# A change to a kernel

A Trainium2 kernel in raw Bass. Each change is traced through the code before it is run; then its result is given, and at the end why.

## The inputs

From the reference program:

~~~python
D_MODEL = 2048
BATCH = 1
SEQ = 256
DEPTH = 1
CHUNK = 64
EPS = 1e-6
D_LRU = 1024
LRU_BLOCKS = 16
LRU_BLOCK = D_LRU // LRU_BLOCKS
CONV_W = 4
LRU_C = 8.0
N_HEADS = 16
N_KV = 4
Q_PER_KV = N_HEADS // N_KV
HEAD_DIM = 64
D_ATTN = N_HEADS * HEAD_DIM
D_KV = N_KV * HEAD_DIM
WINDOW = 128
WIN_CHUNKS = WINDOW // CHUNK
ROT_DIM = HEAD_DIM // 4
ROPE_THETA = 500000.0
D_IN = 2 * D_LRU + D_ATTN + 2 * D_KV
D_MIX = D_LRU + D_ATTN
N_GROUPS = 4
EXPERTS_PER_GROUP = 8
N_EXPERTS = N_GROUPS * EXPERTS_PER_GROUP
TOP_K = 2
D_EXPERT = 512
D_PLE = 256
kernel_name = "hymba_rglru_swa_hiermoe_block"
F32 = jnp.float32
NEG = -1e30
_drawn_inputs = setup_inputs
def setup_inputs(seed: int = 0) -> dict:
    key = jax.random.key(seed)
    ks = iter(jax.random.split(key, 40))
    nrm = lambda shape, scale: jax.random.normal(next(ks), shape, F32) * scale
    gain = lambda shape: 1.0 + 0.02 * jax.random.normal(next(ks), shape, F32)
    a0 = jax.random.uniform(next(ks), (DEPTH, D_LRU), F32, 0.9, 0.999)
    return {
        "x": nrm((BATCH, SEQ, D_MODEL), 1.0),
        "p": nrm((DEPTH, BATCH, SEQ, D_PLE), 1.0),
        "positions": jnp.broadcast_to(jnp.arange(SEQ, dtype=jnp.int32), (BATCH, SEQ)),
        "g_mix": gain((DEPTH, D_MODEL)),
        "w_in": nrm((DEPTH, D_MODEL, D_IN), D_MODEL ** -0.5),
        "conv_w": nrm((DEPTH, CONV_W, D_LRU), CONV_W ** -0.5),
        "conv_b": nrm((DEPTH, D_LRU), 0.01),
        "w_a": nrm((DEPTH, LRU_BLOCKS, LRU_BLOCK, LRU_BLOCK), LRU_BLOCK ** -0.5),
        "b_a": nrm((DEPTH, D_LRU), 0.01),
        "w_i": nrm((DEPTH, LRU_BLOCKS, LRU_BLOCK, LRU_BLOCK), LRU_BLOCK ** -0.5),
        "b_i": nrm((DEPTH, D_LRU), 0.01),
        "lam": jnp.log(a0) - jnp.log1p(-a0),
        "g_q": gain((DEPTH, HEAD_DIM)),
        "g_k": gain((DEPTH, HEAD_DIM)),
        "sinks": nrm((DEPTH, N_HEADS), 0.5),
        "g_out_lru": gain((DEPTH, D_LRU)),
        "g_out_attn": gain((DEPTH, D_ATTN)),
        "w_out": nrm((DEPTH, D_MIX, D_MODEL), D_MIX ** -0.5),
        "g_moe": gain((DEPTH, D_MODEL)),
        "w_rg": nrm((DEPTH, D_MODEL, N_GROUPS), D_MODEL ** -0.5),
        "b_rg": nrm((DEPTH, N_GROUPS), 0.01),
        "w_re": nrm((DEPTH, D_MODEL, N_EXPERTS), D_MODEL ** -0.5),
        "b_re": nrm((DEPTH, N_EXPERTS), 0.01),
        "w1": nrm((DEPTH, N_EXPERTS, D_MODEL, D_EXPERT), D_MODEL ** -0.5),
        "w3": nrm((DEPTH, N_EXPERTS, D_MODEL, D_EXPERT), D_MODEL ** -0.5),
        "w2": nrm((DEPTH, N_EXPERTS, D_EXPERT, D_MODEL), D_EXPERT ** -0.5),
        "w_ple": nrm((DEPTH, D_PLE, D_MODEL), D_PLE ** -0.5),
        "g_ple": gain((DEPTH, D_MODEL)),
        "g_pg": gain((DEPTH, D_MODEL)),
        "w_pg": nrm((DEPTH, D_MODEL, D_MODEL), D_MODEL ** -0.5),
        "b_pg": nrm((DEPTH, D_MODEL), 0.01),
    }
def setup_inputs(seed=0):
    import zlib
    import numpy as np
    out = dict(_drawn_inputs(seed))
    spreads = {}
    factors = {'b_a': 29.883,
     'b_i': 8.0,
     'g_k': 2.997,
     'sinks': 42.88,
     'g_out_lru': 12.336,
     'g_out_attn': 11.025,
     'b_rg': 26.94,
     'b_re': 42.716,
     'g_ple': 138.18,
     'g_pg': 67.175,
     'b_pg': 136.864,
     'g_moe': 6.461}
    for name, (base, spread) in spreads.items():
        noise = np.random.default_rng([zlib.crc32(name.encode()), seed]).standard_normal(out[name].shape)
        drawn = base * np.exp(spread * noise) if base else spread * noise
        out[name] = __import__('jax').numpy.asarray(drawn.astype(out[name].dtype))
    for name, factor in factors.items():
        out[name] = (out[name] * factor).astype(out[name].dtype)
    return out
~~~

## The kernel

This version passes the check below. Parts that the changes do not touch are left out, as marked.

~~~python
import math
from contextlib import ExitStack
import numpy as np
import concourse.bass as bass
from concourse import mybir
P = 128
ALU = mybir.AluOpType
ACT = mybir.ActivationFunctionType
F32 = mybir.dt.float32
I32 = mybir.dt.int32
AX = mybir.AxisListType.X
T, D = 256, 2048
# ... lines 13 to 16 left out
D_LRU, CB = 1024, 8
# ... lines 18 to 21 left out
HALF = ROT // 2
THETA = 500000.0
GROUPS, PER_GROUP = 4, 8
NE = GROUPS * PER_GROUP
# ... lines 26 to 29 left out
NL = GROUPS + NE
RING = 12
CH = 2048
WIN_GROUPS = (4, 5, 6, 0, 1, 2, 3)
WIN_CHUNKS = 4 * len(WIN_GROUPS)
BLOCKS_FROM = 4 * 3
WOUT_B = WIN_CHUNKS
WOUT_A = WIN_CHUNKS + 8
FRONT_CHUNKS = WIN_CHUNKS + 16
EXPERT_CHUNKS = 12
ROUND_CHUNKS = NE * EXPERT_CHUNKS
QUAD = 4
QUADS = NE // QUAD
# ... lines 43 to 49 left out
OPEN = NE - FULL
# ... lines 51 to 63 left out
TWO_PI_3 = math.floor((2 * math.pi - TWO_PI_1 - TWO_PI_2) * 2 ** 27) / 2 ** 27
TWO_PI_4 = 2 * math.pi - TWO_PI_1 - TWO_PI_2 - TWO_PI_3
ROUND_MAGIC = 1.5 * 2 ** 23
PI_BELOW = 3.1415925
# ... lines 68 to 74 stand in the diff
PRODUCTS = 7
STEPS = 14
PAIRS_OF_OUT = 3
ADDED = STEPS * (1 + PAIRS_OF_OUT)
IN_BANKS = (4, 5, 6, 7, 2, 3, 4)
MADE_IN = 8
# ... lines 81 to 123 left out
        after, uses = free[place]
# ... lines 125 to 128 left out
def build(nc, x, p, positions, g_mix, w_in, conv_w, conv_b, w_a, b_a, w_i, b_i, lam, g_q, g_k, sinks,
          g_out_lru, g_out_attn, w_out, g_moe, w_rg, b_rg, w_re, b_re, w1, w3, w2,
          w_ple, g_ple, g_pg, w_pg, b_pg, out):
    with ExitStack() as ctx:
# ... lines 133 to 150 left out
        idx = sb("idx", [P, NE])
# ... lines 152 to 160 left out
        sp = sb("sp", [P, 6, CB])
        trig = sb("trig", [P, 2, NT, HALF])
# ... lines 163 to 171 left out
        xl = part(0, CB * (T + 3), CB, T + 3)
        xl_flat = part(0, CB * T, CB, T)
        xc = part(2072, CB * T, CB, T)
        t1 = part(4120, CB * T, CB, T)
        t2 = part(6168, CB * T, CB, T)
        gt = part(8216, CB * T, CB, T)
# ... lines 178 to 191 left out
        angles = part(14000, 6 * NT * HALF, 6, NT, HALF)
# ... lines 193 to 196 left out
        bd = hs_flat[:, 0:2048].rearrange("p (w c j) -> p w c j", w=2, c=CB)
        S = [part(4120, HEADS * P, HEADS, P), part(6168, HEADS * P, HEADS, P)]
        qT = hs_flat[:, 2048:4096].rearrange("p (j t) -> p j t", j=CB)
        PT = hs_flat[:, 2048:4096].rearrange("p (h q) -> p h q", h=HEADS)
        yT = hs_flat[:, 2048:4096].rearrange("p (c t) -> p c t", c=CB)
# ... lines 202 to 211 left out
        before = part(14592, P)
        ones = part(14720, P)
# ... lines 214 to 218 left out
        route = part(2624, 640, 10, NT, NE)
# ... lines 220 to 222 left out
        rankm = sb("rankm", [P, NT, NE + QUAD])
        comb = sb("comb", [P, NT, NE])
# ... lines 225 to 235 left out
        ps = ctx.enter_context(nc.psum_tensor("ps", [P, 8, 512], F32))
# ... lines 237 to 247 left out
        chunks_used, open_used = sem("chunks_used"), sem("open_used")
        consts_ready = sem("consts_ready")
        pool_step, dve_step, act_step = sem("pool_step"), sem("dve_step"), sem("act_step")
# ... lines 251 to 254 left out
        zeroed, xc_ready = sem("zeroed"), sem("xc_ready")
        gates_ps, gates_ready, lru_act = sem("gates_ps"), sem("gates_ready"), sem("lru_act")
        lru_dve, made_pool = sem("lru_dve"), sem("made_pool")
        lam_act, lam_sum = sem("lam_act"), sem("lam_sum")
# ... lines 259 to 267 left out
        made_dve = sem("made_dve")
# ... lines 269 to 271 left out
        chosen_ready, rank_ps, rounds_ready = sem("chosen_ready"), sem("rank_ps"), sem("rounds_ready")
# ... lines 273 to 309 left out
        w_sums = [part(10264, 2 * CH, 2, CH), hT_flat.rearrange("p (w n) -> p w n", w=2), part(10264, 2 * CH, 2, CH)]
# ... lines 311 to 320 left out
        def w_block(j, half, n):
            return ring[:, (pair_chunk(j) + 2 * n + half) % RING, :]
        def wait_piece(engine, t, n):
            if n < 2:
                engine.wait_ge(pieces_added, ADDED - STEPS + WHOLE_BY[t, n])
            else:
                engine.wait_ge(h_ready, 2 * t + n - 1)
        def w_arrived(engine, j):
            for half, n in ((0, 0), (0, 1), (1, 1)):
                c = pair_chunk(j) + 2 * n + half
                engine.wait_ge(loaded[c % RING], 16 * (c // RING + 1))
        def w_last(engine, j):
            c = pair_chunk(j) + 1
            engine.wait_ge(loaded[c % RING], 16 * (c // RING + 1))
            engine.wait_ge(products_ps, PRODUCTS * (j + 1) + 2)
            return w_block(j, 1, 0)
        block = ctx.enter_context(nc.Block())
        @block.sync
        def _(sp_q):
            def front_chunk(c, src):
                if c >= RING:
                    sp_q.wait_ge(chunks_used, c - RING + 1)
# ... lines 343 to 367 left out
            for p_ in range(LOADS):
                slot = slot_of(2 * p_, 0)
                sp_q.wait_ge(chunks_used, FRONT_CHUNKS + 2 * p_ + 2 - RING)
# ... lines 371 to 381 left out
            for half in range(2):
                for p_ in (4, 5):
                    slot = slot_of(2 * p_) + half
                    sp_q.wait_ge(chunks_used, FRONT_CHUNKS + 2 * half + p_ - 3)
# ... lines 386 to 390 left out
            for p_ in range(4):
                slot = slot_of(2 * p_)
                sp_q.wait_ge(chunks_used, FRONT_CHUNKS + (USED[p_ + 2] if p_ < 3 else EXPERT_CHUNKS + USED[p_]))
                expert_load(2, p_, ring2(slot), loaded[slot])
            sp_q.wait_ge(chunks_used, FRONT_CHUNKS + 2 * EXPERT_CHUNKS)
            w2_load(2)
            sp_q.wait_ge(chunks_used, FRONT_CHUNKS + EXPERT_CHUNKS + W13_CHUNKS)
            for c in range(2):
                sp_q.dma_start(hT_flat[:, CH * c:CH * c + CH], w_ple_v[:, c, :]).then_inc(w_ple_loaded, 16)
            def experts(first, last, used):
                with sp_q.Fori(first, last) as e:
                    for p_ in range(4):
                        slot = slot_of(2 * p_)
                        sp_q.wait_ge(chunks_used, e * EXPERT_CHUNKS + (used + USED[p_] - EXPERT_CHUNKS))
                        expert_load(e, p_, ring2(slot), loaded[slot])
                    sp_q.wait_ge(chunks_used, e * EXPERT_CHUNKS + used)
# ... lines 407 to 410 left out
            with sp_q.If(more > 0):
                with sp_q.Fori(0, more) as r:
                    experts(0, NE, r * ROUND_CHUNKS + (FRONT_CHUNKS + FULL * EXPERT_CHUNKS))
# ... lines 414 to 416 left out
            for g in range(OPEN_QUADS * QUAD_PAIRS):
                q, r = divmod(g, QUAD_PAIRS)
                slot = slot_of(2 * g)
                if g < PAIRS:
                    sp_q.wait_ge(chunks_used, more * ROUND_CHUNKS
# ... lines 422 to 455 left out
        def _(pool):
            steps = [0]
            def step(ins):
                steps[0] += 1
                ins.then_inc(pool_step, 1)
                pool.wait_ge(pool_step, steps[0])
# ... lines 462 to 477 left out
            for w, src in enumerate((w_a, w_i)):
                for half in range(2):
                    pool.dma_start(bd[64 * half:64 * half + 64, w, :, 64 * half:64 * half + 64],
                                   src[0, half:2 * CB:2, :, :].rearrange("c i j -> i c j")).then_inc(bd_loaded, 16)
# ... lines 482 to 486 left out
            def scale_block(c):
                pool.wait_ge(block_copied, c + 1)
                piece = xl[:, c, 3:3 + T] if c < CB else gt[:, c - CB, :]
                pool.tensor_tensor(piece, piece, r_row, ALU.mult).then_inc(in_scaled, 1)
            pool.wait_ge(r_row_ready, 1)
            for c in range(13):
                scale_block(c)
            pool.wait_ge(msBA_ready, 1)
# ... lines 495 to 518 stand in the diff
            pool.affine_select(out=before, in_=ones, compare_op=ALU.is_gt, fill=0.0, base=0,
                               pattern=[[1, P]], channel_multiplier=-1).then_inc(route_consts, 1)
            pool.iota(slot_ids[:, :].rearrange("p (e s) -> p e s", e=QUAD), [[0, QUAD], [1, SLOTS]], base=1, channel_multiplier=0,
                      allow_small_or_imprecise_dtypes=True).then_inc(route_consts, 1)
            pool.iota(idx[:, :], [[1, NE]], base=-FAR, channel_multiplier=0,
# ... lines 524 to 526 left out
            pool.wait_ge(chunks_used, FRONT_CHUNKS + EXPERT_CHUNKS + W13_CHUNKS)
# ... lines 528 to 541 left out
        def _(act):
            a_steps = [0]
            def step(ins):
                a_steps[0] += 1
                ins.then_inc(act_step, 1)
                act.wait_ge(act_step, a_steps[0])
# ... lines 548 to 550 left out
            def copy_x(i):
                act.wait_ge(hT_ps, 2 * i + 1)
                for u in range(2):
                    k = 4 * i + u
                    act.activation(hT[:, k, :], ps[:, X_BANKS[i][0], T * u:T * u + T], ACT.Copy, scale=g_mixT[:, k:k + 1]
# ... lines 556 to 573 left out
            act.dma_start(br_bc[:, GROUPS:NL], b_re.partition_broadcast(P).rearrange("p a d -> p (a d)")).then_inc(small_loaded, 16)
            act.dma_start(pos_i[:, :], positions[0].rearrange("(t p) -> p t", p=P),
                          allow_slow_non_contiguous=True).then_inc(small_loaded, 16)
            act.wait_ge(lam_sum, 1)
# ... lines 578 to 585 stand in the diff
            act.wait_ge(chunks_used, 4)
            for t in range(NT):
# ... lines 588 to 593 stand in the diff
            for t in range(NT):
                act.activation(sqk[t], qk[:, t, :, :], ACT.Square).then_inc(qsq_ready, 1)
            act.activation(vs[64:128, 0, :, :], v[0:64, 0, :, :], ACT.Copy)
            act.activation(vs[0:64, 1, :, :], v[64:128, 0, :, :], ACT.Copy)
            act.activation(vs[64:128, 1, :, :], v[0:64, 1, :, :], ACT.Copy).then_inc(qkv_ready, 1)
            def copy_block(c):
# ... lines 600 to 602 left out
                else:
                    act.wait_ge(chunks_used, BLOCKS_FROM + 4 * (g + 1))
                if c < CB:
                    ins = act.activation(xl[:, c, 3:3 + T], ps[:, c % 2, 0:T], ACT.Copy)
                else:
                    ins = act.activation(gt[:, c - CB, :], ps[:, c % 2, 0:T], ACT.Copy)
# ... lines 609 to 615 left out
            def copy_scores(t):
                act.wait_ge(scores_ps, t + 1)
                for b in range(4):
                    src = ps[:, 4 + b, :].rearrange("p (j k) -> p j k", j=4)
                    dst = S[t].rearrange("p (g j two) k -> p g two j k", g=2, two=2)[:, b // 2, b % 2, :, :]
                    if t == 0:
                        act.activation(dst[64:128], src[64:128], ACT.Copy, scale=HD ** -0.5)
                        ins = act.activation(dst[0:64, :, 64:128], src[0:64, :, 64:128], ACT.Copy, scale=HD ** -0.5)
                    else:
                        ins = act.activation(dst, src, ACT.Copy, scale=HD ** -0.5)
                ins.then_inc(S_ready, 1)
            def exponentials(t):
                act.wait_ge(shifted, 2 * t + 1)
                act.activation(S[t], S[t], ACT.Exp).then_inc(exp_ready, 1)
                act.wait_ge(shifted, 2 * t + 2)
                act.activation(stat[:, 3 * t + 1, :], stat[:, 3 * t + 1, :], ACT.Exp).then_inc(exp_ready, 1)
# ... lines 632 to 665 left out
            for c in range(4):
                act.activation(yT[:, c, :], ps[:, 4 + c // 2, T * (c % 2):T * (c % 2) + T], ACT.Copy,
                               scale=prmT[:, 72 + c:73 + c]).then_inc(yT_act, 1)
            copy_block(13)
            act.wait_ge(ssB_ready, 2)
            for c in range(CB):
                act.wait_ge(gates_ps, c + 1)
                act.activation(t1[:, c, :], ps[:, 4 + c % 4, 0:T], ACT.Sigmoid, bias=prmT[:, 40 + c:41 + c])
                act.activation(t2[:, c, :], ps[:, 4 + c % 4, T:2 * T], ACT.Sigmoid, bias=prmT[:, 48 + c:49 + c]
# ... lines 675 to 690 stand in the diff
            act.dma_start(wr[:, :, GROUPS:NL], w_re[0].rearrange("(k p) e -> p k e", p=P)).then_inc(wr_loaded, 16)
            act.wait_ge(small_loaded, 16 * 7)
            def squares(t, n):
                wait_piece(act, t, n)
# ... lines 695 to 697 left out
            def scale_half(t, half):
                act.activation(hs[:, t, 8 * half:8 * half + 8, :], h_by_k(t)[:, 8 * half:8 * half + 8, :], ACT.Copy,
                               scale=rstd[:, t:t + 1]).then_inc(hs_act, 1)
# ... lines 701 to 704 left out
            act.wait_ge(chunks_used, WOUT_A + 4)
# ... lines 706 to 727 left out
            act.activation(lg[:, :, 0:GROUPS], lg[:, :, 0:GROUPS], ACT.Exp).then_inc(route_exp, 1)
            act.wait_ge(route_shifted, 2)
            act.activation(rcol[:, 4, :], rcol[:, 3, :], ACT.Exp).then_inc(route_exp, 1)
# ... lines 731 to 741 left out
            def make_h_again():
                act.wait_ge(chunks_used, FRONT_CHUNKS + EXPERT_CHUNKS)
                act.activation(h_by_k(1)[:, 8:KD, :], hs[:, 1, 8:KD, :], ACT.Copy, scale=ss[:, 7:8]).then_inc(route_exp, 1)
            def expert(n, ple=None):
                act.wait_ge(chunks_used, n * EXPERT_CHUNKS + (FRONT_CHUNKS + 8))
# ... lines 747 to 754 left out
                elif ple is not None:
                    for u in range(4 * ple - 4, 4 * ple):
                        copy_ple(u)
                act.wait_ge(chunks_used, n * EXPERT_CHUNKS + (FRONT_CHUNKS + EXPERT_CHUNKS))
# ... lines 759 to 771 left out
            with act.If(more > 0):
                with act.Fori(0, more) as r:
                    experts(0, QUADS, r * NE + FULL)
# ... lines 775 to 795 left out
            for i in range(PIECES):
# ... lines 797 to 800 left out
                for kk in range(2):
                    act.activation(hT_pieces[:, i % 2, kk, :], ps[:, 2, T * kk:T * kk + T], ACT.Copy,
                                   scale=gain(1, 4 * i + kk)).then_inc(turn_act, 1)
# ... lines 804 to 813 left out
        def _(dve):
            steps = [0]
            def step(ins):
                steps[0] += 1
                ins.then_inc(dve_step, 1)
                dve.wait_ge(dve_step, steps[0])
# ... lines 820 to 832 left out
            step(dve.tensor_tensor_reduce(out=hs_t[:, 1, :], in0=h[:, 1, :], in1=h[:, 1, :], scale=1.0, scalar=0.0,
# ... lines 834 to 841 left out
            dve.tensor_tensor(x_sums[0], x_block(1, 0), x_block(1, 1), ALU.add).then_inc(made_dve, 1)
            dve.wait_ge(made_dve, 1)
            dve.tensor_tensor(x_sums[1], x_sums[0], x_block(0, 0), ALU.subtract).then_inc(made_dve, 1)
            dve.wait_ge(prm_ps, 2)
            step(dve.tensor_copy(prmT[:, :], ps[:, 1, 0:P]))
            dve.tensor_scalar(sp[:, 4, :], prmT[:, 56:64], -1.0, 0.0, ALU.mult, ALU.max).then_inc(prm_ready, 1)
            dve.wait_ge(prm_ready, 2)
            step(dve.tensor_scalar(sp[:, 5, :], prmT[:, 56:64], 0.0, None, ALU.min))
            dve.scalar_tensor_tensor(out=sp[:, 0, :], in0=sp[:, 5, :], scalar=2.0, in1=prmT[:, 56:64],
                                     op0=ALU.mult, op1=ALU.subtract).then_inc(lam_sum, 1)
            dve.wait_ge(lam_act, 1)
            dve.tensor_scalar(sp[:, 2, :], sp[:, 1, :], 1.0, None, ALU.add).then_inc(lam_sum, 1)
            dve.wait_ge(lam_sum, 2)
            dve.wait_ge(lam_act, 2)
            step(dve.tensor_scalar(sp[:, 5, :], sp[:, 2, :], 1.0, None, ALU.is_equal))
            step(dve.scalar_tensor_tensor(out=sp[:, 2, :], in0=sp[:, 2, :], scalar=-1.0, in1=sp[:, 5, :],
                                          op0=ALU.add, op1=ALU.add))
            step(dve.reciprocal(sp[:, 2, :], sp[:, 2, :]))
            step(dve.tensor_tensor(sp[:, 3, :], sp[:, 3, :], sp[:, 2, :], ALU.mult))
# ... lines 861 to 866 stand in the diff
            dve.wait_ge(made_dve, 2)
            dve.tensor_tensor(x_sums[3], x_block(0, 1), x_sums[1], ALU.subtract).then_inc(made_dve, 1)
            for c in (8, 9, 10, 11):
                dve.wait_ge(loaded[c], 16)
            dve.tensor_tensor(in_sums[0], in_block(1, 1), in_block(0, 1), ALU.subtract).then_inc(made_dve, 1)
            for c in (4, 5):
                dve.wait_ge(loaded[c], 16)
            dve.wait_ge(made_dve, 5)
            dve.tensor_tensor(in_block(0, 1), in_block(0, 1), in_block(0, 0), ALU.subtract).then_inc(made_dve, 1)
            dve.wait_ge(made_dve, 6)
            dve.tensor_tensor(in_sums[1], in_block(1, 1), in_block(0, 1), ALU.subtract).then_inc(made_dve, 1)
# ... lines 878 to 880 left out
            dve.wait_ge(made_dve, 7)
            dve.tensor_tensor(in_block(1, 0), in_block(1, 0), in_sums[1], ALU.subtract).then_inc(made_dve, 1)
            dve.wait_ge(small_loaded, 16 * 7)
            step(dve.tensor_copy(rstd[:, 2:4], pos_i[:, :]))
            for f in range(HALF):
                ins = dve.tensor_scalar(angles[:, 2, :, f], rstd[:, 2:4],
                                        float(np.float32(THETA) ** np.float32(-2.0 * f / ROT)), None, ALU.mult)
            step(ins)
            step(dve.tensor_scalar(angles[:, 3, :, :], angles[:, 2, :, :], 1 / (2 * math.pi), None, ALU.mult))
            step(dve.tensor_scalar(angles[:, 3, :, :], angles[:, 3, :, :], ROUND_MAGIC, None, ALU.add))
            step(dve.tensor_scalar(angles[:, 3, :, :], angles[:, 3, :, :], -ROUND_MAGIC, None, ALU.add))
            for cpi in (TWO_PI_1, TWO_PI_2, TWO_PI_3, TWO_PI_4):
                step(dve.scalar_tensor_tensor(out=angles[:, 2, :, :], in0=angles[:, 3, :, :], scalar=-cpi,
                                              in1=angles[:, 2, :, :], op0=ALU.mult, op1=ALU.add))
            step(dve.tensor_scalar(angles[:, 0, :, :], angles[:, 2, :, :], PI_BELOW, -PI_BELOW, ALU.min, ALU.max))
            step(dve.scalar_tensor_tensor(out=angles[:, 4, :, :], in0=angles[:, 0, :, :], scalar=-1.0,
                                          in1=angles[:, 0, :, :], op0=ALU.mult, op1=ALU.max))
            dve.tensor_scalar(angles[:, 1, :, :], angles[:, 4, :, :], -1.0, math.pi / 2, ALU.mult, ALU.add
                              ).then_inc(lam_sum, 1)
# ... lines 900 to 902 left out
            for i, t, n, earlier in in_steps:
                dve.wait_ge(products_ps, i + 1)
                piece = area[:, 10264 + 1536 * t + 512 * (n + 1):10264 + 1536 * t + 512 * (n + 2)]
                scale = rstd[:, t:t + 1]
                if i == 0:
                    ins = dve.tensor_scalar(piece, ps[:, IN_BANKS[i], :], scale, None, ALU.mult)
                else:
                    dve.wait_ge(pieces_added, earlier)
                    ins = dve.scalar_tensor_tensor(out=piece, in0=ps[:, IN_BANKS[i], :], scalar=scale, in1=piece,
                                                   op0=ALU.mult, op1=ALU.add)
                ins.then_inc(pieces_added, 1)
            for t in range(NT):
# ... lines 915 to 924 left out
                if t == 0:
                    dve.wait_ge(lam_act, 3)
                sin = trig[:, 0, t, :].unsqueeze(1).to_broadcast([P, QK, HALF])
                cos = trig[:, 1, t, :].unsqueeze(1).to_broadcast([P, QK, HALF])
# ... lines 929 to 933 left out
                dve.tensor_tensor(a_, rope[:, 0, :, :], rope[:, 1, :, :], ALU.subtract)
# ... lines 935 to 940 left out
            def convolution(half):
# ... lines 942 to 944 left out
                for j in range(CONV_W):
                    for c in range(4 * half, 4 * half + 4):
                        tap = prmT[:, 8 * j + c:8 * j + c + 1]
                        if j == 0:
                            ins = dve.tensor_scalar(xc[:, c, :], xl[:, c, 0:T], tap, prmT[:, 32 + c:33 + c], ALU.mult, ALU.add)
                        else:
                            ins = dve.scalar_tensor_tensor(out=xc[:, c, :], in0=xl[:, c, j:j + T], scalar=tap,
                                                           in1=xc[:, c, :], op0=ALU.mult, op1=ALU.add)
                    if j < CONV_W - 1:
                        step(ins)
                ins.then_inc(xc_ready, 1)
            dve.wait_ge(zeroed, 4)
            for t in range(NT):
# ... lines 958 to 961 left out
                dve.tensor_tensor(S[t], S[t], mx.unsqueeze(2).to_broadcast([P, HEADS, P]), ALU.subtract).then_inc(shifted, 1)
                dve.tensor_tensor(sk, sink_bc[:, :], mx, ALU.subtract).then_inc(shifted, 1)
                convolution(t)
            for t in range(NT):
# ... lines 966 to 970 left out
                step(dve.reciprocal(den, den))
# ... lines 972 to 984 left out
            for c in range(4, CB):
# ... lines 986 to 989 left out
            def w_difference(j, which, count):
                b11, b12, b22 = w_block(j, 0, 0), w_block(j, 0, 1), w_block(j, 1, 1)
                dve.wait_ge(made_dve, MADE_IN + count - 1)
                if which == 0:
                    w_arrived(dve, j)
                    ins = dve.tensor_tensor(w_sums[j][:, 0, :], b22, b12, ALU.subtract)
                elif which == 1:
                    ins = dve.tensor_tensor(b12, b12, b11, ALU.subtract)
                elif which == 2:
                    ins = dve.tensor_tensor(w_sums[j][:, 1, :], b22, b12, ALU.subtract)
                else:
                    b21 = w_last(dve, j)
                    ins = dve.tensor_tensor(b21, b21, w_sums[j][:, 1, :], ALU.subtract)
                ins.then_inc(made_dve, 1)
            def y_differences(j, count):
                if j:
                    dve.wait_ge(products_ps, PRODUCTS * 2 + 6)
                low, high = [y_block(j, t, 0) for t in range(NT)], [y_block(j, t, 1) for t in range(NT)]
                dve.tensor_tensor(y_sums[:, 0, :, :], low[1], high[1], ALU.add).then_inc(made_dve, 1)
                dve.tensor_tensor(y_sums[:, 2, :, :], low[0], low[1], ALU.subtract).then_inc(made_dve, 1)
                dve.wait_ge(made_dve, MADE_IN + count + 2)
                dve.tensor_tensor(y_sums[:, 1, :, :], y_sums[:, 0, :, :], low[0], ALU.subtract).then_inc(made_dve, 1)
                dve.wait_ge(made_dve, MADE_IN + count + 3)
                dve.tensor_tensor(y_sums[:, 3, :, :], high[0], y_sums[:, 1, :, :], ALU.subtract).then_inc(made_dve, 1)
            w_difference(0, 0, 1)
            w_difference(0, 1, 2)
            w_difference(0, 2, 3)
            def add_products(j, first, last):
                steps_ = ((0, 0, 0, 0), (0, 0, 1, 0), (0, 1, 0, 0), (0, 1, 1, 0), (1, 0, 0, 1),
                          (2, 0, 1, 2), (2, 1, 0, 3), (2, 1, 1, 4), (3, 0, 1, 6), (3, 1, 1, 8),
                          (4, 1, 0, 7), (4, 1, 1, 10), (5, 0, 1, 9), (6, 1, 0, 11))
                for i, t, n, earlier in steps_[first:last]:
                    dve.wait_ge(products_ps, PRODUCTS * (j + 1) + i + 1)
                    dve.wait_ge(pieces_added, STEPS * (j + 1) + earlier)
                    col = 512 * (2 * (j % 2) + n)
                    piece = h[:, t, col:col + 512]
                    scale = (6 if j < 2 else 4) + t
                    dve.scalar_tensor_tensor(out=piece, in0=ps[:, product_bank(PRODUCTS * j + i), :],
                                             scalar=rstd[:, scale:scale + 1], in1=piece, op0=ALU.mult, op1=ALU.add
                                             ).then_inc(pieces_added, 1)
            dve.wait_ge(yT_act, 4)
            dve.wait_ge(yT_dve, 4)
# ... lines 1032 to 1068 stand in the diff
                    dve.wait_ge(products_ps, PRODUCTS * (1 + PAIRS_OF_OUT) + n - 1)
                else:
                    dve.wait_ge(chunks_used, WOUT_A + 2 * (n + 1))
                piece = h[:, t, 512 * n:512 * n + 512]
                dve.scalar_tensor_tensor(out=piece, in0=ps[:, A_BANKS[t, n], :], scalar=rstd[:, 4 + t:5 + t],
# ... lines 1074 to 1092 left out
            def choose(t):
                gl, el = lg[:, t, 0:GROUPS], lg[:, t, GROUPS:NL]
                el_by_group = el.rearrange("p (g e) -> p g e", g=GROUPS)
                g_hot, g_off = route[:, 1, t, 0:GROUPS], route[:, 2, t, 0:GROUPS]
                hot, hot1, hot2, chosen = route[:, 3, t, :], route[:, 4, t, :], route[:, 6, t, :], route[:, 7, t, :]
# ... lines 1098 to 1113 left out
                step(dve.scalar_tensor_tensor(out=hot2, in0=el, scalar=at(2), in1=idx[:, :], op0=ALU.is_equal, op1=ALU.mult))
                step(dve.tensor_reduce(at(7), hot2, AX, ALU.min))
                dve.scalar_tensor_tensor(out=chosen, in0=hot2, scalar=at(7), in1=hot1, op0=ALU.is_equal, op1=ALU.add
                                         ).then_inc(chosen_ready, 1)
# ... lines 1118 to 1124 stand in the diff
            add_A(1, 3)
            root_mean(1)
            dve.wait_ge(xnT_ps, 8)
            dve.tensor_copy(hT[:, 12:KD, P:2 * P], ps[:, XN_BANKS[3], :].rearrange("p (k m) -> p k m", k=4)).then_inc(xnT_dve, 1)
# ... lines 1129 to 1133 left out
            def select_tile(t, columns, slots):
                return dve.tensor_tensor(by_quad(SEL[:, t, :]), by_quad(slots),
                                         rankm[:, t, columns].unsqueeze(2).to_broadcast([P, QUAD, SLOTS]), ALU.is_equal)
# ... lines 1137 to 1149 left out
            def make_h_again():
                dve.wait_ge(chunks_used, FRONT_CHUNKS + EXPERT_CHUNKS)
# ... lines 1152 to 1158 left out
            def quad_of(n0, g0, slots, quad, b, begins=False):
                for e in range(QUAD):
# ... lines 1161 to 1163 left out
                    for t in range(NT):
                        column = bass.ds(quad * QUAD + e, 1)
                        ins = dve.tensor_scalar(SELW[:, t, :], slots, rankm[:, t, column], comb[:, t, column],
# ... lines 1167 to 1204 left out
            dve.wait_ge(rank_ps, 3)
            step(dve.tensor_reduce(most, ps[0:1, 6, 0:NE], AX, ALU.max))
            gl = lg[:, :, 0:GROUPS]
            dve.tensor_tensor(gl, gl, wide(col(0), GROUPS), ALU.subtract).then_inc(route_shifted, 1)
            dve.tensor_tensor(col(3), col(2), col(1), ALU.subtract).then_inc(route_shifted, 1)
            hot1, hot2 = route[:, 4, :, :], route[:, 5, :, :]
            dve.tensor_tensor(hot2, route[:, 7, :, :], hot1, ALU.subtract)
            first_quad(0)
            step(dve.tensor_tensor(ss[:, 6:8], ss[:, 2:4], rstd[:, 0:2], ALU.mult))
            over = route[0:1, 9, 0, 0:ROUNDS - 1]
# ... lines 1215 to 1224 left out
            step(dve.reciprocal(col(6), col(6)))
            step(dve.tensor_tensor(col(7), col(6), col(4), ALU.mult))
            step(dve.tensor_tensor(hot1, hot1, wide(col(6), NE), ALU.mult))
            step(dve.tensor_tensor(hot2, hot2, wide(col(7), NE), ALU.mult))
# ... lines 1229 to 1238 left out
            with dve.If(more > 0):
                dve.tensor_copy(slot_x, ids)
                dve.tensor_copy(rankm[:, :, NE:NE + QUAD], rankm[:, :, FULL:FULL + QUAD]).then_inc(slots_moved, 1)
                dve.wait_ge(slots_moved, 1)
                with dve.Fori(0, more) as r:
                    dve.tensor_scalar(slot_x, slot_x, float(SLOTS), None, ALU.add)
                    dve.tensor_scalar(rankm[:, :, NE:NE + QUAD], rankm[:, :, NE:NE + QUAD], float(SLOTS), None, ALU.add
# ... lines 1246 to 1250 left out
                    with dve.Fori(0, QUADS // 2) as i:
                        for b in range(2):
                            quad_of(r * NE + FULL, gathers, slot_x, i * 2 + b, b)
# ... lines 1254 to 1256 left out
            for j in range(OPEN):
                open_expert(j, more * NE + FULL)
# ... lines 1259 to 1310 left out
        def _(pe_):
            mm = pe_.matmul
# ... lines 1313 to 1330 left out
            def w_in_step(g, kq, k, w):
                for t in range(NT):
                    ins = mm(ps[:, 2 + 2 * g + t, :], hT[:, k, P * t:P * t + P], w[:, k % 4, :],
# ... lines 1334 to 1336 left out
            for kq in range(4):
# ... lines 1338 to 1344 left out
                ins.then_inc(chunks_used, 1)
# ... lines 1346 to 1348 left out
            for t in range(NT):
                ins = mm(ps[:, 0, P * t:P * t + P], ones_row, r_diag[:, t, :], start=True, stop=True)
            ins.then_inc(prm_ps, 1)
            def in_product(i, y, w):
                for kk in range(8):
                    ins = mm(ps[:, IN_BANKS[i], :], y[:, kk, :], w[:, 512 * kk:512 * kk + 512],
# ... lines 1355 to 1363 left out
            pe_.wait_ge(made_dve, 4)
            in_product(2, x_sums[3], in_arrived(1, 1))
            pe_.wait_ge(made_dve, 7)
# ... lines 1367 to 1370 left out
            pe_.wait_ge(made_dve, MADE_IN)
# ... lines 1372 to 1375 left out
            def block_of(c):
# ... lines 1377 to 1379 left out
                for kq in range(4):
                    w = chunk(BLOCKS_FROM + 4 * g + kq)
                    for kk in range(4):
                        k = 4 * kq + kk
                        ins = mm(ps[:, c % 2, 0:T], w[:, kk, P * cb:P * cb + P], hT[:, k, :],
                                 start=(k == 0), stop=(k == KD - 1))
                        if c == 0 and k == 0:
                            ins.then_inc(chunks_used, 8)
                    if cb == 3:
                        ins.then_inc(chunks_used, 1)
                if cb < 3:
                    ins.then_inc(block_ps, 1)
            def turn_qk(t):
# ... lines 1393 to 1396 left out
                for j in range(CB):
# ... lines 1398 to 1400 left out
                for kh in range(KV):
                    for half in range(2):
                        ins = mm(ps[64 * half:64 * half + 64, 6 + t, P * kh:P * kh + P], qk[:, t, HEADS + kh, :],
                                 ident[:, :], start=True, stop=True)
                ins.then_inc(kT_ps, 1)
            def scores(t):
# ... lines 1407 to 1410 left out
                for j in range(CB):
                    for q in range(2):
# ... lines 1413 to 1415 left out
                        for two in range(2):
                            hh = 2 * j + two
                            at = P * (j % 4) + P - (hi - lo)
                            ins = mm(ps[64 * q:64 * q + 64, 4 + 2 * (j // 4) + two, at:at + hi - lo],
# ... lines 1420 to 1431 left out
            def values(t):
# ... lines 1433 to 1436 left out
                for hh in range(HEADS):
                    for q in range(2):
                        vals = (vs if q == 0 else v)[:, t, hh // 4, :]
                        ins = mm(ps[64 * q:64 * q + 64, 2 + hh // 8, HD * (hh % 8):HD * (hh % 8) + HD],
# ... lines 1441 to 1464 left out
            for cb in range(CB):
# ... lines 1466 to 1471 left out
            pe_.wait_ge(xc_ready, 2)
# ... lines 1473 to 1475 left out
            for cb in range(CB):
                if cb >= 4:
                    pe_.wait_ge(gates_ready, cb - 3)
                for w in range(2):
                    ins = mm(ps[:, 4 + cb % 4, T * w:T * w + T], bd[:, w, cb, :], xc[:, cb, :], start=True, stop=True)
# ... lines 1481 to 1483 left out
            def product(j, i, y, w, frees=0):
                m = PRODUCTS * j + i
                if 2 <= m < 6:
                    pe_.wait_ge(gates_ready, CB)
                elif 6 <= m < 8:
                    pe_.wait_ge(block_copied, 2 * CB)
                elif m >= 8:
                    j_, i_ = divmod(m - 8, PRODUCTS)
                    pe_.wait_ge(pieces_added, STEPS * (j_ + 1) + READ_BY[i_])
                for kk in range(4):
                    ins = mm(ps[:, product_bank(m), :], y[:, kk, :], w[:, 512 * kk:512 * kk + 512],
                             start=(kk == 0), stop=(kk == 3))
                    if kk == 0 and frees:
                        ins.then_inc(chunks_used, frees)
                ins.then_inc(products_ps, 1)
            def arrived(j, half, n):
                chunk(pair_chunk(j) + 2 * n + half)
                return w_block(j, half, n)
# ... lines 1502 to 1534 stand in the diff
                    w = chunk(WOUT_A + 2 * n + cq)
                    for kk in range(4):
                        cc = 4 * cq + kk
                        ins = mm(ps[:, A_BANKS[t, n], :], gt[:, cc, P * t:P * t + P], w[:, kk, :],
                                 start=(cc == 0), stop=(cc == CB - 1))
                        if cc == 0 and frees:
                            ins.then_inc(chunks_used, frees)
                    if t == NT - 1:
                        ins.then_inc(chunks_used, 1)
# ... lines 1544 to 1553 left out
            def logits(t, first, last):
                for k in range(first, last):
                    ins = mm(ps[:, 4 * (1 - t), 0:NL], hT[:, k, P * t:P * t + P], wr[:, k, :],
# ... lines 1557 to 1565 left out
            def ple_unit(u):
                n, t = divmod(u, NT)
                for cc in range(2):
                    ins = mm(ps[:, 4 + u % 4, :], pT[:, cc, P * t:P * t + P],
                             hT_flat[:, CH * cc + 512 * n:CH * cc + 512 * n + 512], start=(cc == 0), stop=(cc == 1))
                ins.then_inc(ple_ps, 1)
            pe_.wait_ge(pieces_added, STEPS * 3)
# ... lines 1573 to 1589 left out
            pe_.wait_ge(xnT_act, 7)
            logits(1, 8, 12)
            pe_.wait_ge(chosen_ready, 1)
            pe_.wait_ge(route_consts, 3)
# ... lines 1594 to 1604 stand in the diff
            def gather(b, q, bank=1, signal=gather_ps):
                for k in range(4 * q, 4 * q + 4):
                    for t in range(NT):
                        ins = mm(ps[:, bank, P * (k % 4):P * (k % 4) + P], hs[:, t, k, :], SEL[:, t, :],
                                 start=(t == 0), stop=(t == NT - 1))
                ins.then_inc(signal, 1)
            def scatter(t, bank=4):
                for g in range(4):
                    ins = mm(ps[:, bank + g, :], G[SLOTS * g:SLOTS * g + SLOTS, t, :], YG[SLOTS * g:SLOTS * g + SLOTS, :],
                             start=True, stop=True)
                ins.then_inc(scatter_ps, 1)
            def expert_of(n0, g0, s0, quad, e, b, begins=False, ple=None, copied=0):
# ... lines 1617 to 1632 left out
                for kq in range(4):
# ... lines 1634 to 1637 left out
                    for kk in range(4):
                        k = 4 * kq + kk
                        for half, s in ((0, s1), (1, s3)):
                            g = 2 * (kk % 2) + half
                            ins = mm(ps[SLOTS * g:SLOTS * g + SLOTS, 0, :], XG[:, b, k, SLOTS * e:SLOTS * e + SLOTS],
                                     s[:, D_EXP * kk:D_EXP * kk + D_EXP], start=(k < 2), stop=(k >= KD - 2))
                            if kk == 3:
                                ins.then_inc(chunks_used, 1)
# ... lines 1646 to 1663 left out
                elif ple is not None:
# ... lines 1665 to 1672 left out
                for k in range(4):
                    ins = mm(ps[:, 2, 2 * SLOTS * k:2 * SLOTS * k + 2 * SLOTS], H13[:, k, :], fold[:, :], start=True, stop=True)
# ... lines 1675 to 1681 left out
                for k in range(4):
                    s = arrived(8 + k)
                    for g in range(4):
                        ins = mm(ps[SLOTS * g:SLOTS * g + SLOTS, 3, :], HDN[:, k, :], s[:, 512 * g:512 * g + 512],
                                 start=(k == 0), stop=(k == 3))
                    ins.then_inc(chunks_used, 1)
# ... lines 1688 to 1697 left out
            def open_expert(j, done, gathers):
# ... lines 1699 to 1707 left out
                for kq in range(4):
                    at1 = 4 * (kq // 2) + kq % 2
                    s1, s3 = arrived(at1), arrived(at1 + 2)
                    for kk in range(4):
                        k = 4 * kq + kk
                        for half, s in ((0, s1), (1, s3)):
                            g = 2 * (kk % 2) + half
                            ins = mm(ps[SLOTS * g:SLOTS * g + SLOTS, 0, :], XG[:, b, k, SLOTS * e:SLOTS * e + SLOTS],
# ... lines 1716 to 1743 left out
                for k in range(4):
                    ins = mm(ps[:, 2, 2 * SLOTS * k:2 * SLOTS * k + 2 * SLOTS], H13[:, k, :], fold[:, :], start=True, stop=True)
# ... lines 1746 to 1750 left out
            def w2_piece(i, q):
# ... lines 1752 to 1756 left out
                for k in range(4):
# ... lines 1758 to 1764 left out
                    for e in range(QUAD):
                        ins = mm(ps[SLOTS * e:SLOTS * e + SLOTS, 4 + m % 2, :], HDNs[:, QUAD * q + e, k, :],
                                 rows[:, 512 * e:512 * e + 512], start=(k == 0), stop=(k == 3))
                    ins.then_inc(open_used, 1)
            def scatter_piece(i, q):
# ... lines 1770 to 1773 left out
                elif q == 0:
                    pe_.wait_ge(h_final, NT * i)
                for t in range(NT):
                    ins = mm(ps[:, 6 + t, :], Gs[:, q, t, :], Ys[:, m % 2, :], start=(q == 0), stop=(q == OPEN_QUADS - 1))
# ... lines 1778 to 1870 left out
~~~

## The check

Each version is built for the chip and then run in the instruction-level simulator with its race detector on. The run must end, and the outputs must be finite and agree with the reference within bounds. A version can fail by a data race, a semaphore race, a deadlock, NaN or inf, wrong values, a read of memory that it has not written, or a refusal by the build. The simulator fills memory that was never written with NaN and refuses most reads of bytes that still belong to an earlier tile.

## Change 1, to the kernel above

~~~diff
--- before.py
+++ after.py
@@ -68,7 +68,7 @@
 LOADS = EXPERT_CHUNKS // 2
 AHEAD = 8
 AHEAD_PAIRS = 3
-AWAKE = 2
+AWAKE = 4
 PLE_STEP = {3: 0, 4: 1, 5: 2}
 USED = (3, 4, 7, 8, 10, 12)
 PAIRS = RING // 2
@@ -495,24 +495,10 @@
             pool.tensor_tensor(rstd[:, 6:8], ss[:, 6:8], expo[:, 0:2], ALU.pow).then_inc(rBA_ready, 1)
             for c in range(13, 2 * CB):
                 scale_block(c)
-            pool.wait_ge(chunks_used, WIN_CHUNKS)
-            w_arrived(pool, 1)
-            b11, b12, b22 = w_block(1, 0, 0), w_block(1, 0, 1), w_block(1, 1, 1)
-            pool.tensor_tensor(w_sums[1][:, 0, :], b22, b12, ALU.subtract).then_inc(made_pool, 1)
-            pool.wait_ge(made_pool, 1)
-            pool.tensor_tensor(b12, b12, b11, ALU.subtract).then_inc(made_pool, 1)
-            pool.wait_ge(made_pool, 2)
-            first_b21 = w_last(pool, 0)
-            pool.wait_ge(made_dve, MADE_IN + 3)
-            pool.tensor_tensor(first_b21, first_b21, w_sums[0][:, 1, :], ALU.subtract).then_inc(made_pool, 1)
-            pool.tensor_tensor(w_sums[1][:, 1, :], b22, b12, ALU.subtract).then_inc(made_pool, 1)
             pool.wait_ge(lru_act, 4)
             for c in range(CB):
                 pool.tensor_scalar(gt[:, c, :], gt[:, c, :], prmT[:, 64 + c:65 + c], None, ALU.mult
                                    ).then_inc(made_pool, 1)
-            b21 = w_last(pool, 1)
-            pool.wait_ge(made_pool, 4)
-            pool.tensor_tensor(b21, b21, w_sums[1][:, 1, :], ALU.subtract).then_inc(made_pool, 1)
             pool.wait_ge(msBA_ready, 2)
             pool.tensor_tensor(rstd[:, 4:6], ss[:, 4:6], expo[:, 0:2], ALU.pow).then_inc(rBA_ready, 1)
             step(pool.memset(ones, 1.0))
@@ -578,8 +564,6 @@
             act.activation(sp[:, 1, :], sp[:, 0, :], ACT.Exp).then_inc(lam_act, 1)
             act.wait_ge(lam_sum, 2)
             act.activation(sp[:, 3, :], sp[:, 2, :], ACT.Ln).then_inc(lam_act, 1)
-            act.wait_ge(lam_sum, 4)
-            act.activation(trig[:, :, :, :], angles[:, 0:2, :, :], ACT.Sin).then_inc(lam_act, 1)
             act.wait_ge(rstd_ready, 1)
             act.wait_ge(prm_ps, 3)
             act.activation(r_row, ps[:, 0, 0:T], ACT.Copy).then_inc(r_row_ready, 1)
@@ -588,6 +572,8 @@
                 ins = act.activation(qk[:, t, 0:8, :], ps[:, 2 + t, :].rearrange("p (h d) -> p h d", h=8), ACT.Copy,
                                      scale=rstd[:, t:t + 1])
             ins.then_inc(qkv_ready, 1)
+            act.wait_ge(lam_sum, 4)
+            act.activation(trig[:, :, :, :], angles[:, 0:2, :, :], ACT.Sin).then_inc(lam_act, 1)
             act.wait_ge(zeroed, 1)
             act.wait_ge(pieces_added, STEPS)
             act.wait_ge(qkv_ready, 1)
@@ -675,16 +661,20 @@
                                ).then_inc(gates_ready, 1)
             act.wait_ge(gates_ready, CB)
             act.wait_ge(lam_sum, 3)
+            act.wait_ge(xc_ready, 2)
+            for c in range(CB):
+                ins = act.activation(xl_flat[:, c, :], t1[:, c, :], ACT.Exp, scale=sp[:, 1, c:c + 1])
+            ins.then_inc(lru_act, 1)
+            act.wait_ge(lru_act, 1)
             for c in range(CB):
                 ins = act.activation(t1[:, c, :], t1[:, c, :], ACT.Tanh, scale=sp[:, 5, c:c + 1])
-            ins.then_inc(lru_act, 1)
+            step(ins)
+            act.activation(t1[:, :, :], t1[:, :, :], ACT.Sqrt).then_inc(lru_act, 1)
             copy_block(14)
             copy_block(15)
             act.wait_ge(in_scaled, 2 * CB)
             act.activation(gt[:, :, :], gt[:, :, :], ACT.Gelu_apprx_tanh).then_inc(lru_act, 1)
             act.wait_ge(lru_dve, 1)
-            act.activation(t1[:, :, :], t1[:, :, :], ACT.Sqrt).then_inc(lru_act, 1)
-            act.wait_ge(lru_dve, 2)
             act.activation(t1[:, :, :], gt[:, :, :], ACT.Square).then_inc(lru_act, 1)
             act.wait_ge(msBA_ready, 2)
             act.dma_start(wr[:, :, 0:GROUPS], w_rg[0].rearrange("(k p) g -> p k g", p=P)).then_inc(wr_loaded, 16)
@@ -861,6 +851,7 @@
             step(dve.tensor_tensor(sp[:, 3, :], sp[:, 3, :], sp[:, 5, :], ALU.add))
             step(dve.tensor_tensor(sp[:, 3, :], sp[:, 3, :], sp[:, 1, :], ALU.mult))
             step(dve.tensor_tensor(sp[:, 5, :], sp[:, 3, :], sp[:, 4, :], ALU.add))
+            step(dve.tensor_scalar(sp[:, 1, :], sp[:, 5, :], -8.0, None, ALU.mult))
             dve.tensor_scalar(sp[:, 5, :], sp[:, 5, :], 4.0, None, ALU.mult).then_inc(lam_sum, 1)
             dve.wait_ge(prm_ps, 3)
             dve.tensor_tensor(x_sums[2], x_block(0, 0), x_block(1, 0), ALU.subtract).then_inc(made_dve, 1)
@@ -1032,37 +1023,36 @@
             dve.wait_ge(gates_ps, CB)
             y_differences(0, 3)
             dve.wait_ge(gates_ready, CB)
-            dve.tensor_tensor(t2, t2, xc, ALU.mult)
-            dve.wait_ge(lru_act, 1)
-            step(dve.tensor_scalar(xl_flat, t1, 1.0, None, ALU.add))
-            dve.reciprocal(xl_flat, xl_flat).then_inc(lru_dve, 1)
-            dve.wait_ge(lru_dve, 1)
-            dve.tensor_scalar(xc, xl_flat, 2.0, -1.0, ALU.mult, ALU.add)
+            step(dve.tensor_tensor(t2, t2, xc, ALU.mult))
+            dve.wait_ge(lru_act, 2)
+            step(dve.scalar_tensor_tensor(out=t1, in0=xl_flat, scalar=1.0, in1=t1, op0=ALU.add, op1=ALU.mult))
+            step(dve.tensor_tensor(t2, t2, t1, ALU.mult))
+            for c in range(CB):
+                ins = dve.tensor_tensor_scan(xc[:, c, :], xl_flat[:, c, :], t2[:, c, :], 0.0, ALU.mult, ALU.add)
+            step(ins)
             dve.wait_ge(lru_act, 3)
-            step(dve.scalar_tensor_tensor(out=xl_flat, in0=t1, scalar=2.0, in1=xl_flat, op0=ALU.mult, op1=ALU.mult))
-            step(dve.tensor_tensor(t2, t2, xl_flat, ALU.mult))
-            for c in range(CB):
-                ins = dve.tensor_tensor_scan(xl_flat[:, c, :], xc[:, c, :], t2[:, c, :], 0.0, ALU.mult, ALU.add)
-            step(ins)
-            dve.wait_ge(lru_act, 2)
-            dve.tensor_tensor(gt, gt, xl_flat, ALU.mult).then_inc(lru_dve, 1)
+            dve.tensor_tensor(gt, gt, xc, ALU.mult).then_inc(lru_dve, 1)
+            w_difference(0, 3, 8)
             dve.wait_ge(rBA_ready, 1)
-            add_products(0, 0, STEPS)
-            w_difference(2, 0, 8)
-            w_difference(2, 1, 9)
-            w_difference(2, 2, 10)
+            add_products(0, 0, 5)
+            dve.wait_ge(chunks_used, WIN_CHUNKS)
+            for which in range(3):
+                w_difference(1, which, 9 + which)
+            add_products(0, 5, STEPS)
             dve.wait_ge(lru_act, 4)
             dve.tensor_reduce(ysum, t1.rearrange("p c t -> p t c"), AX, ALU.add).then_inc(made_dve, 1)
-            add_products(1, 0, 12)
+            add_products(1, 0, 5)
+            w_difference(1, 3, 13)
+            for which in range(3):
+                w_difference(2, which, 14 + which)
             dve.wait_ge(ssA_ps, 1)
             dve.tensor_scalar(ss[:, 4:6], ps[:, 0, 0:NT], 1.0 / D_LRU, EPS, ALU.mult, ALU.add).then_inc(msBA_ready, 1)
-            add_products(1, 12, 13)
-            dve.wait_ge(made_pool, 4 + CB)
-            y_differences(2, 11)
-            add_products(1, 13, STEPS)
+            dve.wait_ge(made_pool, CB)
+            y_differences(2, 16)
+            add_products(1, 5, STEPS)
             dve.wait_ge(rBA_ready, 2)
             add_products(2, 0, 5)
-            w_difference(2, 3, 16)
+            w_difference(2, 3, 21)
             add_products(2, 5, STEPS)
             def add_A(t, n):
                 if t == 0:
@@ -1118,7 +1108,7 @@
             def rank(t):
                 dve.wait_ge(chosen_ready, t + 1)
                 dve.wait_ge(rank_ps, t + 1)
-                step(dve.scalar_tensor_tensor(out=rankm[:, t, 0:NE], in0=ps[:, 5, NE * t:NE * t + NE], scalar=1.0,
+                step(dve.scalar_tensor_tensor(out=rankm[:, t, 0:NE], in0=ps[:, 5 - t, NE * t:NE * t + NE], scalar=1.0,
                                               in1=route[:, 7, t, :], op0=ALU.add, op1=ALU.mult))
             dve.wait_ge(route_consts, 3)
             choose(0)
@@ -1502,33 +1492,23 @@
             def pair(j):
                 product(j, 0, y_block(j, 0, 0), arrived(j, 0, 0), 4 * (j > 0))
                 product(j, 1, y_block(j, 0, 1), arrived(j, 1, 0))
-                if j == 0:
-                    pe_.wait_ge(made_dve, MADE_IN + 7)
-                elif j == 1:
-                    pe_.wait_ge(made_pool, 4)
-                else:
-                    pe_.wait_ge(made_dve, MADE_IN + 15)
+                pe_.wait_ge(made_dve, MADE_IN + (7, 11, 20)[j])
                 product(j, 2, y_sums[:, 1, :, :], w_sums[j][:, 1, :])
                 product(j, 3, y_sums[:, 0, :, :], arrived(j, 0, 1))
                 product(j, 4, y_sums[:, 2, :, :], w_sums[j][:, 0, :])
                 if j == 1:
-                    pe_.wait_ge(made_dve, MADE_IN + 11)
+                    pe_.wait_ge(made_dve, MADE_IN + 12)
                     pe_.wait_ge(pieces_added, STEPS * 2)
                     for t in range(NT):
                         ins = mm(ps[:, 0, t:t + 1], ysum[:, P * t:P * t + P], ones_c[:, 0:1], start=True, stop=True)
                     ins.then_inc(ssA_ps, 1)
                 product(j, 5, y_sums[:, 3, :, :], arrived(j, 1, 1))
-                if j == 0:
-                    pe_.wait_ge(made_pool, 3)
-                elif j == 1:
-                    pe_.wait_ge(made_pool, 5 + CB)
-                else:
-                    pe_.wait_ge(made_dve, MADE_IN + 16)
+                pe_.wait_ge(made_dve, MADE_IN + (8, 13, 21)[j])
                 product(j, 6, y_block(j, 1, 1), arrived(j, 1, 0))
             pair(0)
             pair(1)
             pe_.wait_ge(msBA_ready, 2)
-            pe_.wait_ge(made_pool, 4 + CB)
+            pe_.wait_ge(made_pool, CB)
             pair(2)
             def w_out_A(t, n, frees=0):
                 for cq in range(2):
@@ -1594,11 +1574,11 @@
             mm(ps[:, 5, 0:NE], before, route[:, 7, 0, :], start=True, stop=True).then_inc(rank_ps, 1)
             pe_.wait_ge(xnT_dve, 1)
             logits(1, 12, KD)
+            mm(ps[:, 4, NE:2 * NE], ones, route[:, 7, 0, :], start=True, stop=False)
             for _ in range(AWAKE):
                 mm(ps[:, 7, :], ident[:, :], hs[:, 0, 0:4, :], start=True, stop=True)
             pe_.wait_ge(chosen_ready, 2)
-            mm(ps[:, 5, NE:2 * NE], ones, route[:, 7, 0, :], start=True, stop=False)
-            mm(ps[:, 5, NE:2 * NE], before, route[:, 7, 1, :], start=False, stop=True).then_inc(rank_ps, 1)
+            mm(ps[:, 4, NE:2 * NE], before, route[:, 7, 1, :], start=False, stop=True).then_inc(rank_ps, 1)
             for t in range(NT):
                 ins = mm(ps[0:1, 6, 0:NE], ones[:, 0:1], route[:, 7, t, :], start=(t == 0), stop=(t == NT - 1))
             ins.then_inc(rank_ps, 1)
~~~

### Trace

1. Diff in order.
- `AWAKE` 2 to 4: more matmuls into bank 7.
- Pool: loses the pair 1 differences and `first_b21`; `made_pool` now counts only the `gt` scalings.
- ACT: Sin moves behind the `qk` copies.
- ACT: Exp into `xl_flat`, then Tanh and Sqrt in `t1`; `lru_act` is renumbered.
- DVE: a write to `sp[:, 1]`; a new recurrence whose result goes to `xc`; all weight differences, with new `made_dve` counts.
- `rank` reads bank `5 - t`.
- PE: new wait values; the rank 1 group moves to bank 4.

2. `made_dve`, with MADE_IN = 8 as the base. Do counts and waits agree? The first three `w_difference` calls give +1, +2, +3. `y_differences(0, 3)` waits for +5 and +6 and ends at +7. `w_difference(0, 3, 8)` waits for +7 and gives +8. The pair 1 loop gives +9, +10, +11. `ysum` gives +12, and `w_difference(1, 3, 13)` waits for +12. The pair 2 loop gives +14 to +16. `y_differences(2, 16)` waits for +18 and +19 and ends at +20; `w_difference(2, 3, 21)` gives +21. PE waits for (7, 11, 20), 12 and (8, 13, 21). All match, with DVE the only incrementer printed.

3. `made_pool`: the scalings give 1 to 8. PE before `pair(2)` and DVE before `y_differences(2, 16)` wait for CB = 8, so all of `gt` is scaled. No printed wait uses an old value.

4. Does the DVE order form a cycle with PE? `w_difference(0, 3, 8)` waits for products_ps 7 + 2, meaning product(0,1). Products m = 0 and 1 need none of the later DVE results. `add_products(0, 0, 5)` touches i = 0 and 1 only. Then `chunks_used` 28: 4 from the first group, 8 at block 0, and 16 from four block groups, which is WIN_CHUNKS. The lines placing blocks 14 and 15 are left out, but product m = 6 waits for `block_copied` 16, so they precede it on the same in-order queue. ACT copies them after Sqrt, with no DVE wait in between except gates, `lam_sum` and `xc_ready`, all signalled earlier. `w_difference(1, ...)` needs chunks 32 to 35; their slots need `chunks_used` of at most 24. Product(0,6) needs +8, already given. No cycle up to here.

5. Pair 1 onward. `add_products(1, 0, 5)` needs products_ps 16; product m = 8 needs pair 0 pieces, all added. `w_last(dve, 1)` also waits for 16, so PE has read the original b21. Pair 2 chunks 36 to 39 need `chunks_used` 25 to 28. `ssA_ps` needs +12 and pieces_added 28: both exist. `y_differences(2, 16)` waits for products_ps 20, product(1,5). That is m = 12, needing pair 0 pieces only, and PE needs +11 and +12 before it. Product(2,2) needs +20, and m = 16 and above need pair 1 pieces, which DVE adds after `y_differences`. Those adds need up to product(1,6), released by +13. This closes without a hang.

6. Buffers of the differences. `w_sums[2]` is `w_sums[0]`: its readers are products (0,2) and (0,4) and DVE's own (0,3). DVE has passed `add_products(0, 5, STEPS)`, hence products_ps 14, and `w_difference` waits for its own latest count. `w_sums[1]` is `hT_flat`: the block matmuls read hT, and `chunks_used` 28 comes from the last of them; the Trainium skill's TensorE page states matmuls complete in program order. Pair 1 reads of the differences in b12 and b21 by PE wait for +11 and +13. Pair 0 slots are freed by product(1,0), which follows product(0,6), which waited for DVE.

7. Is the recurrence the same function? `sp[:, 5]` before its last scaling is s = softplus(-lam), at least 0. `sp[:, 1]` becomes -8s and `sp[:, 5]` 4s. With r in `t1`, Exp gives a = exp(-8sr) and Tanh gives t = (1-a)/(1+a). Then (a+1)·sqrt(t) = sqrt((1-a)(1+a)), the required factor. The old form 2/(1+t) - 1 also equals a. The Sqrt input is not negative. The new `sp[:, 1]` write follows stepped reads, and the next DVE instruction raises `lam_sum` to 3, after this step completed; ACT waits for 3.

8. Ordering around it. `xl_flat` covers columns 0 to 2048 and `xc` starts at 2072. Exp overwrites `xl` after `xc_ready` 2, the end of the convolution. ACT waits for `lru_act` 1 before Tanh overwrites `t1`, and `step(ins)` precedes Sqrt. DVE waits for `lru_act` 2 before reading both. `t2 * xc` is stepped before the scan writes `xc`; PE's reads of `xc` ended at `gates_ps` 8. The scan is stepped before `gt * xc`. Gelu is `lru_act` 3, and DVE waits for it. Square waits for `lru_dve` 1, and Pool and `ysum` wait for `lru_act` 4. `route` lies in `xc` at 2624, but its DVE writes come after `lru_act` 4, which transitively follows the last `xc` read.

9. Moved Sin. Could `angles` be overwritten first? They occupy 14000 to 14096. The `qk` pieces end at 10264 + 3072 = 13336. `w_sums[0]` reaches 14360, but DVE writes it after rope, which waited for `lam_act` 3. `lam_act` keeps its 1, 2, 3 order. The `r_row` copy now precedes `lam_sum` 4; its address is left out, so its separation from `angles` cannot be confirmed, and nothing printed makes them overlap.

10. Bank 0 for `ssA`: PE waits for pieces_added 28, covering the pair 0 products. DVE reads it before `msBA_ready` 2, and PE waits for that before pair 2. The change removes none of this.

11. Rank groups. Group 1 uses bank 4, columns 32 to 64; logits(0) had columns 0 to 36 there. Is that still needed? `chosen_ready` 1 follows `choose(0)`, which reads `lg`, so the logits were evacuated. `xnT_act` 7 and `xnT_dve` 1 also precede the group, closing the transposes, and `add_A` finished before it. The first matmul has `start=True`; the AWAKE matmuls use bank 7; the second has `start=False` on the same columns. By the Trainium skill's PSUM page `first_mm` clears bits of its own bank only, so the sum survives. `logits(1)` ended in bank 0 beforehand. `ones` is guarded by `route_consts` 3. DVE reads bank 5 for t = 0 and bank 4 for t = 1 after `rank_ps` 2. PE's next printed write is bank 6.

12. AWAKE: two more 512-column writes to bank 7, between the same neighbours, reading `ident` and `hs` only. No result comes from them, and the following `chosen_ready` wait still stands.

13. Weighing. Counts, slots, algebra and banks agree. The riskiest new access is the bank 4 group over the old logits columns, closed by `pe_.wait_ge(chosen_ready, 1)`; the scan into `xc` is closed by `step(dve.tensor_tensor(t2, t2, xc, ALU.mult))`. What remains is the unseen placement of `r_row` and any unseen wait on a renumbered semaphore. The forecast is a pass.

Verdict before the run: it passes the check (chance of passing: 80 in 100).

### Result

The version passed the check. It also gave the right result on a Trainium2 chip.

## Why change 1 passed

A near version failed with a data race:

~~~text
PsumBankConflict: PSUM bank conflict (core 0): DVE READ(ps) and the earlier PE WRITE(ps) both use PSUM bank 5, partitions 0-31, and nothing orders them: the earlier instruction is PE instruction #788 and engine DVE is only synchronized with PE instructions through #783.
Prior Instruction I-3826 :  PE Matmult out=[dt.float32@ps_set+2592:[[4096, 128], [1, 32]]] in=[dt.float32@area_set+3072:[[15128, 128], [1, 32]], dt.float32@area_set+14720:[[15128, 128], [1, 128]]] start_tensor_calc=True stop_tensor_calc=False tile_size=(128, 128) tile_position=(0, 0) 
[cut]
~~~

From that version to this one:

~~~diff
--- before.py
+++ after.py
@@ -1109,5 +1109,5 @@
                 dve.wait_ge(chosen_ready, t + 1)
                 dve.wait_ge(rank_ps, t + 1)
-                step(dve.scalar_tensor_tensor(out=rankm[:, t, 0:NE], in0=ps[:, 5, NE * t:NE * t + NE], scalar=1.0,
+                step(dve.scalar_tensor_tensor(out=rankm[:, t, 0:NE], in0=ps[:, 5 - t, NE * t:NE * t + NE], scalar=1.0,
                                               in1=route[:, 7, t, :], op0=ALU.add, op1=ALU.mult))
             dve.wait_ge(route_consts, 3)
@@ -1575,9 +1575,9 @@
             pe_.wait_ge(xnT_dve, 1)
             logits(1, 12, KD)
-            mm(ps[:, 5, NE:2 * NE], ones, route[:, 7, 0, :], start=True, stop=False)
+            mm(ps[:, 4, NE:2 * NE], ones, route[:, 7, 0, :], start=True, stop=False)
             for _ in range(AWAKE):
                 mm(ps[:, 7, :], ident[:, :], hs[:, 0, 0:4, :], start=True, stop=True)
             pe_.wait_ge(chosen_ready, 2)
-            mm(ps[:, 5, NE:2 * NE], before, route[:, 7, 1, :], start=False, stop=True).then_inc(rank_ps, 1)
+            mm(ps[:, 4, NE:2 * NE], before, route[:, 7, 1, :], start=False, stop=True).then_inc(rank_ps, 1)
             for t in range(NT):
                 ins = mm(ps[0:1, 6, 0:NE], ones[:, 0:1], route[:, 7, t, :], start=(t == 0), stop=(t == NT - 1))
~~~

The easiest place to break was the rank group of the second token tile. The change issues its first matmul, `ones` against `route[:, 7, 0, :]`, before `pe_.wait_ge(chosen_ready, 2)`. At that point DVE may still be in `rank(0)`, which reads bank 5 and needs only `chosen_ready` 1 and `rank_ps` 1.

The near version wrote that early matmul to bank 5. Its message gives the output offset 2592 = 5·512 + 32, so columns 32 to 63, and an operand at 14720, which is `ones`. The DVE reader is not named; it is likely `rank(0)` on columns 0 to 31. The columns are disjoint, but the rule, from the message and the Trainium skill's PSUM page, goes by bank and quadrant. DVE was ordered only through PE #783, and the write was #788.

`mm(ps[:, 4, NE:2 * NE], ones, ...)` removes the shared bank, and `ps[:, 5 - t, ...]` makes `rank(1)` follow. Bank 4's earlier contents, the logits of tile 0, are covered by `pe_.wait_ge(chosen_ready, 1)`, and `rank(1)` reads after `rank_ps` 2. The kernel before the change kept both matmuls in bank 5 behind `chosen_ready` 2; that DVE runs `rank(0)` before that signal is likely, since its call is left out.

The trace in hindsight. The forecast was right. Step 11 decided it: it placed the early group in bank 4, kept `rank(0)` on bank 5 and closed bank 4 with `chosen_ready` 1. It did not ask what the early issue would do to `rank(0)` in a shared bank. Step 5 is false in "which DVE adds after `y_differences`": `add_products(1, 0, 5)` adds the first five pair 1 pieces before `y_differences(2, 16)`, and only the other nine come after it. Its "m = 16 and above need pair 1 pieces" is true but starts one product late: m = 15 already does, since (15 - 8) divided by 7 gives pair index 1 and the wait `STEPS * 2 + READ_BY[0]`. Step 12 is false in "between the same neighbours": the `ones` matmul now stands directly before the AWAKE matmuls, where `logits(1, 12, KD)` stood. Step 9 rested on the left-out address of `r_row`, and step 11 on the left-out copy of the logits; the pass found no fault in either.

To carry over. When a matmul is moved ahead of a wait, list which PSUM banks other engines may still be reading at the new point, and compare by bank and 32-partition quadrant, not by column.
